# A change to a kernel

A Trainium2 kernel in raw Bass. Each change is traced through the code before it is run; then its result is given, and at the end why.

## The inputs

From the reference program:

~~~python
D_MODEL = 1024
BATCH = 1
SEQ = 512
DEPTH = 2
HALF = D_MODEL // 2
HGRN_HEADS = 4
HGRN_DIM = HALF // HGRN_HEADS
HGRN_CHUNK = 64
FOX_HEADS = 8
FOX_DIM = HALF // FOX_HEADS
LRU_WIDTH = HALF
LRU_BLOCKS = 8
LRU_BLOCK_DIM = LRU_WIDTH // LRU_BLOCKS
LRU_C = 8.0
CONV_WIDTH = 4
SB_HEADS = 8
SB_DIM = HALF // SB_HEADS
Q_BLOCK = 128
D_FF = -(-8 * D_MODEL // (3 * 256)) * 256
N_EVEN = (DEPTH + 1) // 2
N_ODD = DEPTH // 2
ALPHA = (2 * DEPTH) ** 0.25
BETA = (8 * DEPTH) ** -0.25
EVEN_IN = 7 * HALF + FOX_HEADS
ODD_IN = 2 * LRU_WIDTH + 3 * HALF
EPS = 1e-5
MLA_HEADS = 4
MLA_Q_LORA = 384
MLA_KV_LORA = 256
MLA_NOPE_DIM = 128
MLA_ROPE_DIM = 64
MLA_V_DIM = 128
MLA_WIDTH = MLA_HEADS * MLA_V_DIM
ROPE_THETA = 10000.0
MLSTM_HEADS = 4
MLSTM_HEAD_DIM = 64
MLSTM_WIDTH = MLSTM_HEADS * MLSTM_HEAD_DIM
MLSTM_CONV = 5
MLSTM_CHUNK = 64
FNET_GROUPS = 4
FNET_GROUP_DIM = 64
FNET_WIDTH = FNET_GROUPS * FNET_GROUP_DIM
MIX_WIDTH = MLA_WIDTH + MLSTM_WIDTH + FNET_WIDTH
def setup_inputs(seed=0):
    out = dict(first_inputs(seed))
    for name, value in second_inputs(seed + 1).items():
        if name != "x":
            out[name + "_2"] = value
    return out
def setup_inputs(seed=0):
    import zlib
    import numpy as np
    out = dict(_drawn_inputs(seed))
    spreads = {}
    factors = {'ev_fox_bf': 200.0,
     'hgrn_lb': 5.236,
     'ev_hgrn_norm_g': 8.0,
     'od_conv_b': 2.778,
     'od_gate_a_b': 8.0,
     'od_gate_x_b': 8.0,
     'ffn1_norm_2': 4.626,
     'mix_norm_2': 2.941,
     'mla_q_norm_2': 8.0,
     'mla_kv_norm_2': 8.0,
     'mlstm_conv_b_2': 3.094,
     'mlstm_i_bias_2': 8.0,
     'mlstm_head_norm_2': 22.623,
     'mlstm_skip_2': 8.0,
     'fnet_b_2': 14.085,
     'ffn2_norm_2': 6.132,
     'ple_gate_norm_2': 27.598,
     'ple_post_norm_2': 19.202,
     'final_norm_2': 21.867}
    for name, (base, spread) in spreads.items():
        noise = np.random.default_rng([zlib.crc32(name.encode()), seed]).standard_normal(out[name].shape)
        drawn = base * np.exp(spread * noise) if base else spread * noise
        out[name] = __import__('jax').numpy.asarray(drawn.astype(out[name].dtype))
    for name, factor in factors.items():
        out[name] = (out[name] * factor).astype(out[name].dtype)
    return out
~~~

## The kernel

This version passes the check below. Parts that the changes do not touch are left out, as marked.

~~~python
from collections import namedtuple
from contextlib import ExitStack, contextmanager
import numpy as np
import concourse.bass as bass
# ... lines 5 to 10 stand in the diff
AX = mybir.AxisListType
P = 128
T = 512
NB = T // P
D = 1024
DT = D // P
HALF_T = 4
# ... lines 18 to 23 left out
HEADS = 8
HD = 64
MLA_HEADS = 4
ML_HEADS = 4
LEVELS = 7
ALPHA = 4 ** 0.25
EPS = 1e-5
EPS_2 = 1e-6
NEG = -1e30
ROUND = 1.5 * 2.0 ** 23
def sbuf(nc, name, shape, dtype):
    return nc.sbuf_tensor(f"{name}_{nc.next_id()}", shape, dtype)
@contextmanager
def stage(nc, names):
    sems = [nc.alloc_semaphore(f"{n}_{nc.next_id()}") for n in names.split()]
    yield namedtuple("Stage", names)(*sems)
    nc.clear_and_free_semaphores(sems)
    nc.all_engine_barrier()
# ... lines 42 to 60 left out
        self.hi = ctx.enter_context(sbuf(nc, "w_high", [P, SPLIT_SLOTS, JOB], F32R))
        self.lo = ctx.enter_context(sbuf(nc, "w_low", [P, SPLIT_SLOTS, JOB], F32R))
# ... lines 63 to 108 left out
    def parts(self, off, u, c0, n=P):
# ... lines 110 to 117 left out
    def __init__(self, kind, src, tiles, gain=None, bias=None):
        self.kind, self.src, self.tiles, self.gain, self.bias = kind, src, tiles, gain, bias
# ... lines 120 to 215 left out
def linear_stage(nc, C, segments, source=None, stats=None):
# ... lines 217 to 235 left out
        def _(sp):
            W.fetch(sp, S, jobs)
# ... lines 238 to 315 left out
        def _(act):
            consume(act, "act", W.high)
            if stats:
                stats.end_act(nc, C, act, S)
        @block.vector
        def _(dve):
            nc.vector.sem_inc(S.evacuated, 4)
            if stats:
                stats.start_dve(nc, dve, S, h_sum)
            consume(dve, "dve", W.low)
            if stats:
                stats.end_dve(nc, C, dve, S)
        @block.gpsimd
        def _(pool):
            if stats:
                stats.start_pool(nc, pool, S, sq_sum)
            if source:
                source.on_pool(nc, C, pool, S, ring)
            if stats:
                repeat(pool, DT, lambda k, u: stats.tile_pool(nc, pool, S, k, u, squares, sq_sum))
# ... lines 336 to 338 left out
        self.kt, self.tiles, self.n, self.x0 = kt, tiles, n, x0
        self.off = 0
        self.done0 = 0
def feature(jobs, write, by, kt=DT, tiles=1, x0=0):
    return Segment("feature", jobs, write, by, kt, tiles, T, x0)
def token(jobs, write, by, kt, n, x0=0):
    return Segment("token", jobs, write, by, kt, 1, n, x0)
def to_tiles(nc, dst, first=0, tiles=1, scale=1.0):
    def write(act, S, k, u, t, psum):
        at = first + tiles * u + t + tiles * 4 * k
        return nc.scalar.activation(dst[:, bass.ds(at, 1), :], psum[:, :], ACT.Copy, scale=scale)
    return write
# ... lines 351 to 361 left out
def ffn_stage(nc, C, keep, scale, source=None, stats=None):
# ... lines 363 to 373 left out
            def _(sp):
                W.fetch(sp, S, jobs)
# ... lines 376 to 494 left out
        def _(act):
            for t in range(tiles):
                nc.scalar.copy(C.xhi[:, t, :], src[:, t, :]).then_inc(S.high, 1)
        @block.gpsimd
        def _(pool):
            for t in range(0, tiles, 2):
                pool.wait_ge(S.high, t + 1)
                nc.gpsimd.tensor_tensor(C.xlo[:, t, :], src[:, t, :], C.xhi[:, t, :].bitcast(F32),
                                        ALU.subtract).then_inc(S.low_even, 1)
        @block.vector
        def _(dve):
            for t in range(1, tiles, 2):
                dve.wait_ge(S.high, t + 1)
                nc.vector.tensor_tensor(C.xlo[:, t, :], src[:, t, :], C.xhi[:, t, :].bitcast(F32),
                                        ALU.subtract).then_inc(S.low_odd, 1)
def norm_stage(nc, C, src, tiles, gain, eps, bias=None, x0=0, split=True, out=None):
# ... lines 511 to 569 left out
            def _(pool):
                if split:
                    for t in range(0, tiles, 2):
                        pool.wait_ge(S.high, t + 1)
                        nc.gpsimd.tensor_tensor(C.xlo[:, x0 + t, :], dst[:, t, :],
                                                C.xhi[:, x0 + t, :].bitcast(F32),
                                                ALU.subtract).then_inc(S.low_even, 1)
# ... lines 577 to 582 left out
        def sb(name, shape):
            return ctx.enter_context(sbuf(nc, name, shape, F32))
        probs = sb("probs", [P, 2, T])
        probs_t = sb("probs_t", [P, 2, T])
        o_rows = sb("o_rows", [P, 2, HALF_T * P])
        top = sb("top", [P, n_units])
        bias = sb("exp_bias", [P, n_units])
        total = sb("total", [P, n_units])
# ... lines 591 to 679 left out
def hgrn_stage(nc, C, prj, kk, va):
    with ExitStack() as ctx:
        def sb(name, shape):
            return ctx.enter_context(sbuf(nc, name, shape, F32))
# ... lines 684 to 698 left out
        masks = sb("level_masks", [P, LEVELS, P])
# ... lines 700 to 706 left out
        with stage(nc, "fetched act_step dve_step lb_in lb_exp f_ready logs_ready b_ready diff_ready decay_ready "
# ... lines 708 to 710 left out
            def _(sp):
                sp.dma_start(masks[:, :, :], C.level_dram).then_inc(S.fetched, 16)
# ... lines 713 to 869 left out
            def _(pool):
# ... lines 871 to 881 left out
                for h in range(HALF_T):
# ... lines 883 to 893 left out
                    if h:
                        pool.wait_ge(S.o_done, h)
                    nc.gpsimd.tensor_tensor(qd[:, :], q[h], eb[:, :], ALU.mult).then_inc(S.q_ready, 1)
            @block.tensor
            def _(pe):
                pe.wait_ge(S.dve_step, 2 + 2 + 5 + HALF_T)
                for h in range(HALF_T):
                    for l in range(LEVELS + 1):
# ... lines 902 to 909 left out
                        for c in range(NB):
                            at = slice(c * P, (c + 1) * P)
# ... lines 912 to 914 left out
                        if l == 0:
# ... lines 916 to 921 left out
                            mm.then_inc(S.turned, 1)
# ... lines 923 to 935 left out
                    for c in range(NB):
                        at = slice(c * P, (c + 1) * P)
                        mm = nc.tensor.matmul(C.bank[6][:, at], va[:, c, h * P:(h + 1) * P], st[:, at],
                                              start=True, stop=c == 0)
                        if c:
                            mm = nc.tensor.matmul(C.bank[6][:, at], state[:, c - 1, :], qd[:, at],
                                                  start=False, stop=True)
                    mm.then_inc(S.o_done, 1)
# ... lines 944 to 971 stand in the diff
            return ctx.enter_context(sbuf(nc, name, shape, F32))
# ... lines 973 to 1004 stand in the diff
            return ctx.enter_context(sbuf(nc, name, shape, F32))
        wg = sb("gate_weights", [P, 8, P])
# ... lines 1007 to 1011 left out
        with stage(nc, "fetched lam_abs lam_exp act_step dve_step conv_done gates_done r_ready sp_ready "
                       "tanh_ready ratio_ready root_ready y_ready") as S, nc.Block() as block:
            @block.sync
            def _(sp):
                sp.dma_start(wg[:, :, :], gates).then_inc(S.fetched, 16)
            @block.tensor
            def _(pe):
                pe.wait_ge(S.fetched, 16)
                for t in range(HALF_T):
                    pe.wait_ge(S.conv_done, t + 1)
                    nc.tensor.matmul(C.bank[t][:, :], wg[:, t, :], xc[:, t, :], start=True, stop=True)
                    nc.tensor.matmul(C.bank[4 + t][:, :], wg[:, 4 + t, :], xc[:, t, :], start=True,
                                     stop=True).then_inc(S.gates_done, 1)
            @block.scalar
            def _(act):
                steps = 0
                nc.scalar.activation(lam[:, 0, :], C.par("lambda", 0, 4), ACT.Abs).then_inc(S.act_step, 1)
                act.wait_ge(S.act_step, 1)
                nc.scalar.activation(lam[:, 1, :], lam[:, 0, :], ACT.Exp, scale=-1.0).then_inc(S.lam_exp, 1)
                for t in range(HALF_T):
                    act.wait_ge(S.gates_done, t + 1)
                    nc.scalar.activation(rr[:, t, :], C.bank[t][:, :], ACT.Sigmoid,
                                         bias=C.par("gate_a_b", t)).then_inc(S.act_step, 1)
                    nc.scalar.activation(ii[:, t, :], C.bank[4 + t][:, :], ACT.Sigmoid,
                                         bias=C.par("gate_x_b", t)).then_inc(S.r_ready, 1)
                act.wait_ge(S.act_step, 1 + HALF_T)
                act.wait_ge(S.sp_ready, 1)
                for t in range(HALF_T):
                    nc.scalar.activation(aa[:, t, :], rr[:, t, :], ACT.Tanh,
                                         scale=lam[:, 4, t:t + 1]).then_inc(S.tanh_ready, 1)
# ... lines 1042 to 1045 left out
                for t in range(HALF_T):
                    nc.scalar.activation(aa[:, t, :], rr[:, t, :], ACT.Exp,
                                         scale=lam[:, 5, t:t + 1]).then_inc(S.act_step, 1)
# ... lines 1049 to 1097 left out
                                            ALU.mult).then_inc(S.y_ready, 1)
def stick_breaking_stage(nc, C, prj, v):
    widths = [T - b * P for b in range(NB)]
# ... lines 1101 to 1201 stand in the diff
            return ctx.enter_context(sbuf(nc, name, shape, F32))
        prj = sb("projections", [P, 16, T])
        v = sb("sb_v", [P, NB, T])
        linear_stage(nc, C, [feature(8, to_tiles(nc, prj), "act"),
                             feature(4, to_tiles(nc, prj, 8, 1, HD ** -0.5), "act"),
                             feature(4, to_tiles(nc, prj, 12), "act"),
# ... lines 1208 to 1212 left out
def rope_table_stage(nc, C):
# ... lines 1214 to 1218 left out
    with ExitStack() as ctx:
# ... lines 1220 to 1222 left out
        with stage(nc, "fetched dve_step sin_in cos_in done") as S, nc.Block() as block:
            @block.sync
            def _(sp):
                sp.dma_start(pos[:, :], C.pos_dram).then_inc(S.fetched, 16)
            @block.vector
            def _(dve):
# ... lines 1229 to 1233 left out
                dve.wait_ge(S.fetched, 16)
# ... lines 1235 to 1250 left out
            def _(act):
                act.wait_ge(S.sin_in, 1)
                nc.scalar.activation(C.sin[:, :], C.sin[:, :], ACT.Sin).then_inc(S.done, 1)
                act.wait_ge(S.cos_in, 1)
                nc.scalar.activation(C.cos[:, :], C.cos[:, :], ACT.Sin).then_inc(S.done, 1)
def rope_stage(nc, C, qr, prj, kr):
    with ExitStack() as ctx:
        cosx = ctx.enter_context(sbuf(nc, "x_cos", [P, 3, T], F32))
        with stage(nc, "k_copied turned cos_done sin_done roped") as S, nc.Block() as block:
            @block.scalar
            def _(act):
                nc.scalar.copy(kr[0:HD, :], prj[0:HD, 11, :]).then_inc(S.k_copied, 1)
                nc.scalar.copy(kr[HD:P, :], prj[0:HD, 11, :]).then_inc(S.k_copied, 1)
            @block.tensor
            def _(pe):
                for i, x in enumerate((qr[:, 0, :], qr[:, 1, :], kr[:, :])):
                    if i == 2:
                        pe.wait_ge(S.k_copied, 2)
                    nc.tensor.matmul(C.bank[i][:, :], C.rotate, x, start=True,
                                     stop=True).then_inc(S.turned, 1)
            @block.vector
            def _(dve):
                for i, x in enumerate((qr[:, 0, :], qr[:, 1, :], kr[:, :])):
# ... lines 1274 to 1276 left out
                    dve.wait_ge(S.turned, i + 1)
# ... lines 1278 to 1281 left out
def mla(nc, C, L, prj, mix):
    norm_stage(nc, C, prj[:, 0:3, :], 3, lambda t: C.par("q_norm", 3 * L + t), EPS_2)
    norm_stage(nc, C, prj[:, 3:5, :], 2, lambda t: C.par("kv_norm", 2 * L + t), EPS_2, x0=3)
    with ExitStack() as ctx:
        def sb(name, shape):
            return ctx.enter_context(sbuf(nc, name, shape, F32))
# ... lines 1288 to 1295 left out
        def scores(pe, bank, h, qb, keys):
            r = slice(HD * (h % 2), HD * (h % 2) + HD)
            at = slice(qb * P, (qb + 1) * P)
            nc.tensor.matmul(bank[:, :], qs[:, h, at], kn[:, h, :], start=True, stop=False)
            return nc.tensor.matmul(bank[:, :], qs[r, 4 + h // 2, at], kr[r, :], start=False, stop=True)
        softmax_attention_stage(nc, C, MLA_HEADS, P, scores, v, mix, 0, False, (P + HD) ** -0.5)
def mlstm(nc, C, L, prj, mv, mix):
    G = 2 * ML_HEADS
    with ExitStack() as ctx:
        def sb(name, shape):
            return ctx.enter_context(sbuf(nc, name, shape, F32))
# ... lines 1307 to 1313 stand in the diff
            return gates.enter_context(sbuf(nc, name, shape, F32))
        sw = held("small_weights", [P, 4, P])
        gi = held("i_pre", [G, T])
        lf = held("log_f", [G, T])
        gw = held("gate_work", [G, T])
# ... lines 1319 to 1326 stand in the diff
            @block.gpsimd
            def _(pool):
                nc.gpsimd.tensor_copy(v1[:, :, :, 0:HD], mv[:, :, :].rearrange(
                    "p b (h d) -> p b h d", d=HD)).then_inc(S.v_ready, 1)
                nc.gpsimd.memset(v1[:, :, :, HD:HD + 1], 1.0).then_inc(S.v_ready, 1)
            @block.scalar
            def _(act):
                nc.scalar.activation(gi[:, :], prj[64:64 + G, 11, :], ACT.Copy).then_inc(S.gates_in, 1)
                nc.scalar.activation(lf[:, :], prj[96:96 + G, 11, :], ACT.Copy).then_inc(S.gates_in, 1)
                act.wait_ge(S.dve_step, 2)
                nc.scalar.activation(gw[:, :], lf[:, :], ACT.Abs).then_inc(S.act_step, 1)
                act.wait_ge(S.act_step, 1)
                nc.scalar.activation(gw[:, :], gw[:, :], ACT.Exp, scale=-1.0).then_inc(S.act_step, 1)
                act.wait_ge(S.act_step, 2)
                nc.scalar.activation(gw[:, :], gw[:, :], ACT.Ln, bias=1.0).then_inc(S.log_ready, 1)
                act.wait_ge(S.conv_done, 2)
                nc.scalar.activation(xc[:, :, :], xc[:, :, :], ACT.Silu).then_inc(S.act_step, 1)
                act.wait_ge(S.mapped, 4)
# ... lines 1345 to 1350 stand in the diff
            @block.tensor
            def _(pe):
                pe.wait_ge(S.fetched, 16)
# ... lines 1354 to 1357 left out
                pe.wait_ge(S.scans_ready, 4)
# ... lines 1359 to 1365 left out
            def _(dve):
# ... lines 1367 to 1388 left out
                dve.wait_ge(S.log_ready, 1)
                chain(nc.vector.scalar_tensor_tensor(lf[:, :], lf[:, :], 0.0, gw[:, :], ALU.min, ALU.subtract))
                for d in range(2):
# ... lines 1392 to 1395 left out
                                                       ALU.add, ALU.max))
                    nc.vector.tensor_tensor(ga[:, d, :], fsum[:, d, :], gm[:, d, :],
# ... lines 1398 to 1403 stand in the diff
        gates.close()
        ww = sb("exp_weights", [P, 2, T])
        wt = sb("m_weights_t", [P, 2, NB, T])
# ... lines 1407 to 1409 left out
        with stage(nc, "dve_step products exp_done weighted summed den_abs added") as S, \
# ... lines 1411 to 1414 left out
            def _(pe):
                def numer(n):
# ... lines 1417 to 1427 left out
                    mm.then_inc(S.summed, 1)
                for n, (d, h) in enumerate(units):
                    r, t = slice(HD * (h % 2), HD * (h % 2) + HD), h // 2
                    for b in range(NB):
                        s = n * NB + b
                        if s >= 2:
                            pe.wait_ge(S.weighted, s - 1)
                        lo, hi = span(d, b)
# ... lines 1436 to 1444 stand in the diff
                        numer(n - 1)
                numer(len(units) - 1)
            @block.scalar
            def _(act):
                def magnitude(n):
                    act.wait_ge(S.summed, n + 1)
# ... lines 1451 to 1453 left out
                    nc.scalar.activation(den[:, n % 2, :], psum[:, :, HD], ACT.Abs).then_inc(S.den_abs, 1)
                for n, (d, h) in enumerate(units):
                    for b in range(NB):
                        s = n * NB + b
                        lo, hi = span(d, b)
# ... lines 1459 to 1461 left out
                        nc.scalar.activation(ww[:, s % 2, lo:hi], C.bank[2 + s % 2][:, lo:hi], ACT.Exp,
                                             bias=cols[:, 0, d, b, 4 * d + h:4 * d + h + 1]
                                             ).then_inc(S.exp_done, 1)
# ... lines 1465 to 1468 left out
            def _(dve):
# ... lines 1470 to 1492 left out
                for n, (d, h) in enumerate(units):
                    for b in range(NB):
                        s = n * NB + b
                        lo, hi = span(d, b)
                        dve.wait_ge(S.exp_done, s + 1)
# ... lines 1498 to 1519 left out
            def _(pe):
                pe.wait_ge(S.scaled, 1)
                for t in range(2):
                    for b in range(NB):
                        mm = nc.tensor.transpose(C.bank[t][:, b * P:(b + 1) * P],
                                                 hh[:, b, t * P:(t + 1) * P], C.ident)
                    mm.then_inc(S.turned, 1)
# ... lines 1527 to 1548 left out
        def sb(name, shape):
            return ctx.enter_context(sbuf(nc, name, shape, F32))
# ... lines 1551 to 1557 left out
            def _(sp):
                sp.dma_start(dft[:, :, :, :], C.dft_dram).then_inc(S.fetched, 16)
                sp.dma_start(fw[:, :, :], C.small_dram[:, 12 + 6 * L:14 + 6 * L, :]).then_inc(S.fetched, 16)
# ... lines 1561 to 1582 left out
            def _(dve):
                for b in range(NB):
                    dve.wait_ge(S.channels_done, b + 1)
                    nc.vector.tensor_copy(zc[:, b, :, :], C.bank[b][:, :].rearrange(
                        "p (g c) -> p g c", g=2)).then_inc(S.copied, 1)
# ... lines 1588 to 1600 left out
            def _(sp):
                sp.dma_start(p_t[:, :, :], C.p_dram[L, :, :, :]).then_inc(S.fetched, 16)
                sp.wait_ge(S.fetched, 16)
# ... lines 1604 to 1613 left out
                def _(pool):
                    for t in range(DT):
                        nc.gpsimd.tensor_tensor(gate[:, t, :], gate[:, t, :], e[:, t, :],
                                                ALU.mult).then_inc(S.gated, 1)
                @block.vector
                def _(dve):
                    for t in range(DT):
                        dve.wait_ge(S.gated, t + 1)
                        nc.vector.tensor_tensor(C.h[:, t, :], C.h[:, t, :], gate[:, t, :],
                                                ALU.add).then_inc(S.added, 1)
# ... lines 1624 to 1627 left out
    ffn_stage(nc, C, 1.0, 0.5, stats=Statistics("rms", EPS_2))
    with ExitStack() as ctx:
        def sb(name, shape):
            return ctx.enter_context(sbuf(nc, name, shape, F32))
        prj = sb("projections", [P, 12, T])
# ... lines 1633 to 1642 left out
    ffn_stage(nc, C, 1.0, 0.5, source=rms(C, "ffn2_norm", L), stats=Statistics("rms", EPS_2))
    ple_stages(nc, C, L)
def layer_norm(C, layer, which):
    at = 16 * layer + 8 * which
    return Input("layer", C.h, DT, gain=lambda t: C.par("ln_g", at + t),
                 bias=lambda t: C.par("ln_b", at + t))
class Core:
    pass
def program(nc, x, stream, params, consts, small, dft, levels, p, pos, out, sizes, param_at, const_at, upto=99):
    with ExitStack() as ctx:
        C = Core()
        C.bank = [ctx.enter_context(nc.psum_tensor(f"bank{i}", [P, T], F32)) for i in range(8)]
        C.h = ctx.enter_context(sbuf(nc, "h", [P, DT, T], F32))
# ... lines 1656 to 1662 stand in the diff
        C.par = lambda name, at=0, n=1: par[:, param_at[name] + at:param_at[name] + at + n]
# ... lines 1664 to 1690 stand in the diff
        stats = Statistics("layer", EPS)
        steps = [lambda: even_layer(nc, C),
# ... lines 1693 to 1703 left out
        with sbuf(nc, "result", [P, DT, T], F32) as res:
# ... lines 1705 to 1707 left out
            with stage(nc, "stored") as S, nc.Block() as block:
                @block.sync
                def _(sp):
                    sp.dma_start(out, src[:, :, :]).then_inc(S.stored, 16)
                    sp.wait_ge(S.stored, 16)
def feature_jobs(w, tiles=1, kt_job=None):
# ... lines 1714 to 1722 left out
def wide(w, at, width=P):
# ... lines 1724 to 1728 left out
    both = [j for pair in zip(feature_jobs(gate), feature_jobs(up)) for j in pair]
    return both + feature_jobs(down, kt_job=DOWN)
def pack_stream(i):
# ... lines 1732 to 1734 left out
    q, f, v, g, qb, kb, vb = cut
# ... lines 1736 to 1764 left out
def pack_params(i):
    def cols(v):
        return np.ascontiguousarray(v).reshape(-1, P).T
    G = 2 * ML_HEADS
# ... lines 1769 to 1774 left out
    parts = [("hgrn_lb", cols(i["hgrn_lb"])), ("hgrn_norm", cols(i["ev_hgrn_norm_g"])),
# ... lines 1776 to 1788 left out
def join(parts):
    at, n = {}, 0
    for name, a in parts:
        at[name] = n
        n += a.shape[1]
    return np.ascontiguousarray(np.concatenate([a for _, a in parts], axis=1)), at
def constants():
# ... lines 1796 to 1802 stand in the diff
    for m in range(P):
        if m % HD < half:
# ... lines 1805 to 1809 left out
    ang = 2 * np.pi * (np.outer(k, k) % HD) / HD
    two = np.eye(2)
    norm = (T * HD) ** -0.5
    parts.append(("dft_channels", np.concatenate([np.kron(two, np.cos(ang)), np.kron(two, np.sin(ang))], 1)))
    levels = np.zeros((P, LEVELS, P), np.float32)
# ... lines 1815 to 1824 stand in the diff
    dft = dft.reshape(2, NB, P, T).transpose(2, 0, 1, 3)
    con, at = join([(n, np.asarray(a, np.float32)) for n, a in parts])
    return con, at, levels, np.ascontiguousarray(dft.astype(np.float32))
def pack_small(i):
# ... lines 1829 to 1833 left out
    parts = [pairs(i["od_gate_a_w"][0]), pairs(i["od_gate_x_w"][0])]
# ... lines 1835 to 1839 left out
def pack(inputs):
# ... lines 1841 to 1843 left out
    consts, const_at, levels, dft = constants()
# ... lines 1845 to 1862 left out
~~~

## The check

Each version is built for the chip and then run in the instruction-level simulator with its race detector on. The run must end, and the outputs must be finite and agree with the reference within bounds. A version can fail by a data race, a semaphore race, a deadlock, NaN or inf, wrong values, a read of memory that it has not written, or a refusal by the build. The simulator fills memory that was never written with NaN and refuses most reads of bytes that still belong to an earlier tile. The race detector takes semaphore waits and drains, with what follows from them, as order. Queue order serves between TensorE's matmuls and transposes, except in the row-tile case below; on another engine it does not order a compute instruction's write after an earlier compute instruction's read, whatever the distance. It also counts as data races, when nothing orders them, two engines on one PSUM bank and 32-partition quadrant, reads included; two matmuls from different row tiles of one tiling mode into one bank and quadrant; and two Pool instructions in which different Q7 cores both read or both write the same 16 partitions, the cores being counted from each operand's start partition. A wait on an engine's compute instruction covers its earlier compute instructions. Most reads of SBUF or PSUM bytes last written under another tensor's name are refused, padding included.

## Change 1, to the kernel above

~~~diff
--- before.py
+++ after.py
@@ -5,6 +5,7 @@
 from concourse import mybir
 F32 = mybir.dt.float32
 F32R = mybir.dt.float32r
+BF16 = mybir.dt.bfloat16
 I32 = mybir.dt.int32
 ACT = mybir.ActivationFunctionType
 ALU = mybir.AluOpType
@@ -944,28 +945,33 @@
                     pe.wait_ge(S.squared, h + 1)
                     nc.tensor.matmul(C.bank[7][:, :], C.ones, norm[:, :], start=True,
                                      stop=True).then_inc(S.var, 1)
-def fox_decay_stage(nc, C, f, c, work):
-    with stage(nc, "biased mag expd logd low summed") as S, nc.Block() as block:
+def fox_decay_stage(nc, C, f, c_hi, c_lo, work):
+    c = work[0:HEADS, 1, :]
+    with stage(nc, "biased mag expd logd low summed high_ready split") as S, nc.Block() as block:
         @block.vector
         def _(dve):
             nc.vector.tensor_scalar(f, f, C.par("fox_bf")[0:HEADS, :], None, ALU.add).then_inc(S.biased, 1)
             dve.wait_ge(S.logd, 1)
-            nc.vector.scalar_tensor_tensor(c, f, 0.0, work[0:HEADS, :], ALU.min,
+            nc.vector.scalar_tensor_tensor(c, f, 0.0, work[0:HEADS, 0, :], ALU.min,
                                            ALU.subtract).then_inc(S.low, 1)
             dve.wait_ge(S.low, 1)
             nc.vector.tensor_scalar(c, c, -1.0, None, ALU.mult).then_inc(S.low, 1)
             dve.wait_ge(S.low, 2)
             nc.vector.tensor_tensor_scan(c, C.ones_row, c, 0.0, ALU.mult,
                                          ALU.add).then_inc(S.summed, 1)
+            dve.wait_ge(S.high_ready, 1)
+            nc.vector.tensor_tensor(c_lo[:, :], c, c_hi[:, :].bitcast(F32), ALU.subtract).then_inc(S.split, 1)
         @block.scalar
         def _(act):
             act.wait_ge(S.biased, 1)
-            w = work[0:HEADS, :]
+            w = work[0:HEADS, 0, :]
             nc.scalar.activation(w, f, ACT.Abs).then_inc(S.mag, 1)
             act.wait_ge(S.mag, 1)
             nc.scalar.activation(w, w, ACT.Exp, scale=-1.0).then_inc(S.expd, 1)
             act.wait_ge(S.expd, 1)
             nc.scalar.activation(w, w, ACT.Ln, bias=1.0).then_inc(S.logd, 1)
+            act.wait_ge(S.summed, 1)
+            nc.scalar.copy(c_hi[:, :], c).then_inc(S.high_ready, 1)
 def even_layer(nc, C):
     with ExitStack() as ctx:
         def sb(name, shape):
@@ -973,32 +979,28 @@
         prj = sb("projections", [P, 21, T])
         va = sb("hgrn_v", [P, NB, T])
         vb = sb("fox_v", [P, NB, T])
-        linear_stage(nc, C, [feature(21, to_tiles(nc, prj), "act"),
+        linear_stage(nc, C, [feature(12, to_tiles(nc, prj), "act"),
+                             feature(4, to_tiles(nc, prj, 12, 1, HD ** -0.5), "act"),
+                             feature(5, to_tiles(nc, prj, 16), "act"),
                              token(4, to_token_rows(nc, va), "dve", 2, T),
                              token(4, to_token_rows(nc, vb), "dve", 2, T)],
                      source=Input("plain", C.h, DT))
         with sbuf(nc, "hgrn_k", [P, HALF_T, T], F32) as kk:
             hgrn_stage(nc, C, prj, kk, va)
-        with sbuf(nc, "fox_c", [HEADS, T], F32) as c, sbuf(nc, "fox_w", [HEADS, T], F32) as w:
-            fox_decay_stage(nc, C, prj[0:HEADS, 20, :], c[:, :], w)
+        with sbuf(nc, "fox_w", [HEADS, 2, T], F32) as w, sbuf(nc, "fox_c_high", [HEADS, T], F32R) as c_hi, \
+                sbuf(nc, "fox_c_low", [HEADS, T], F32R) as c_lo:
+            fox_decay_stage(nc, C, prj[0:HEADS, 20, :], c_hi, c_lo, w)
             def scores(pe, bank, h, qb, keys):
                 r, t = slice(HD * (h % 2), HD * (h % 2) + HD), h // 2
                 nc.tensor.matmul(bank[:, 0:keys], prj[r, 12 + t, qb * P:(qb + 1) * P],
                                  prj[r, 16 + t, 0:keys], start=True, stop=False)
-                nc.tensor.matmul(bank[:, 0:keys], C.pick[:, h, :], c[:, 0:keys],
-                                 start=False, stop=False)
-                return nc.tensor.matmul(bank[:, qb * P:keys], C.ident, C.mask_after,
+                for part in (c_hi, c_lo):
+                    nc.tensor.matmul(bank[:, 0:keys], C.pick(h), part[:, 0:keys], start=False, stop=False)
+                return nc.tensor.matmul(bank[:, qb * P:keys], C.ident_bf, C.mask_after,
                                         start=False, stop=True)
-            scale_stage(nc, C, prj, 12, 4, HD ** -0.5)
             softmax_attention_stage(nc, C, HEADS, HD, scores, vb, prj, 4, True, 1.0)
         linear_stage(nc, C, [feature(DT, residual(nc, C, ALPHA, 1.0), "dve")],
                      source=Input("plain", prj, DT), stats=Statistics("layer", EPS))
-def scale_stage(nc, C, x, t0, tiles, scale):
-    with stage(nc, "scaled") as S, nc.Block() as block:
-        @block.vector
-        def _(dve):
-            nc.vector.tensor_scalar(x[:, t0:t0 + tiles, :], x[:, t0:t0 + tiles, :], scale, None,
-                                    ALU.mult).then_inc(S.scaled, 1)
 def lru_stage(nc, C, prj, gates):
     with ExitStack() as ctx:
         def sb(name, shape):
@@ -1101,101 +1103,135 @@
     at = [sum(widths[:b]) for b in range(NB)]
     total = sum(widths)
     place = [(0, 0), (1, 0), (2, 0), (2, widths[2])]
-    spans = [(0, 0, widths[0]), (1, at[1], widths[1]), (2, at[2], widths[2] + widths[3])]
+    pieces = [(2, at[2], widths[2] + widths[3], (3, 2)), (1, at[1], widths[1], (1,)), (0, at[0], widths[0], (0,))]
     with ExitStack() as ctx:
-        def sb(name, shape):
-            return ctx.enter_context(sbuf(nc, name, shape, F32))
-        mag = sb("magnitude", [P, total])
-        sp_ = sb("softplus", [P, total])
-        wt = sb("weights_t", [P, total])
-        o_rows = sb("o_rows", [P, NB, T])
-        with stage(nc, "z_done mag_ready exp_ready log_ready soft_ready sp_masked r_done w_ready o_done "
-                       "o_copied turned turned_used") as S, nc.Block() as block:
+        def sb(name, shape, dtype=F32):
+            return ctx.enter_context(sbuf(nc, name, shape, dtype))
+        soft = sb("softplus", [P, 2, total])
+        hi = sb("softplus_high", [P, total], F32R)
+        lo = sb("softplus_low", [P, total], F32R)
+        wt = sb("weights_t", [P, 2, total])
+        minus = sb("minus_triangle_and_ones", [P, 2, P], F32R)
+        with stage(nc, "minus_set z_done mag_ready exp_done log_done soft_ready sp_masked high_ready "
+                       "low_ready r_done w_ready o_done o_copied") as S, nc.Block() as block:
+            def bank(h, i):
+                return C.bank[3 * (h % 2) + i]
             @block.tensor
             def _(pe):
-                def z(h, b, bank, col, stop):
+                def z(h):
                     r, t = slice(HD * (h % 2), HD * (h % 2) + HD), h // 2
-                    return nc.tensor.matmul(bank[:, col:col + widths[b]],
-                                            prj[r, 12 + t, b * P:(b + 1) * P], prj[r, 8 + t, b * P:],
-                                            start=True, stop=stop)
-                for h in range(HEADS):
-                    if h:
-                        pe.wait_ge(S.soft_ready, 3 * h)
-                    for b in range(NB):
-                        mm = z(h, b, C.bank[place[b][0]], place[b][1], True)
-                    mm.then_inc(S.z_done, 1)
-                    pe.wait_ge(S.sp_masked, NB * (h + 1))
-                    if h:
-                        pe.wait_ge(S.w_ready, 3 * h)
-                    for b in range(NB):
-                        bank, col = C.bank[3 + place[b][0]], place[b][1]
-                        z(h, b, bank, col, False)
-                        nc.tensor.matmul(bank[:, col:col + widths[b]], C.minus_from,
-                                         sp_[:, at[b]:at[b] + widths[b]], start=False, stop=False)
-                        for j in range(b + 1, NB):
-                            nc.tensor.matmul(bank[:, col + widths[b] - widths[j]:col + widths[b]],
-                                             C.minus_ones, sp_[:, at[j]:at[j] + widths[j]],
-                                             start=False, stop=False)
-                        mm = nc.tensor.matmul(bank[:, col:col + P], C.ident, C.mask_upto,
-                                              start=False, stop=True)
-                    mm.then_inc(S.r_done, 1)
+                    if h >= 2:
+                        pe.wait_ge(S.w_ready, 3 * (h - 1))
+                    for i, a, n, blocks in pieces:
+                        for b in blocks:
+                            col = place[b][1]
+                            mm = nc.tensor.matmul(bank(h, i)[:, col:col + widths[b]],
+                                                  prj[r, 12 + t, b * P:(b + 1) * P], prj[r, 8 + t, b * P:],
+                                                  start=True, stop=True)
+                        mm.then_inc(S.z_done, 1)
+                def less_r(h):
+                    for m, (i, a, n, blocks) in enumerate(pieces):
+                        pe.wait_ge(S.low_ready, 3 * h + m + 1)
+                        for b in blocks:
+                            col, end = place[b][1], place[b][1] + widths[b]
+                            for part in (hi, lo):
+                                nc.tensor.matmul(bank(h, i)[:, col:end], minus[:, 0, :],
+                                                 part[:, at[b]:at[b] + widths[b]], start=False, stop=False,
+                                                 skip_group_check=True)
+                                for j in range(b + 1, NB):
+                                    nc.tensor.matmul(bank(h, i)[:, end - widths[j]:end], minus[:, 1, :],
+                                                     part[:, at[j]:at[j] + widths[j]],
+                                                     start=False, stop=False, skip_group_check=True)
+                            mm = nc.tensor.matmul(bank(h, i)[:, col:col + P], C.ident_bf, C.mask_upto,
+                                                  start=False, stop=True, skip_group_check=True)
+                        mm.then_inc(S.r_done, 1)
+                def weigh(h):
                     pe.wait_ge(S.w_ready, 3 * (h + 1))
                     if h >= 2:
                         pe.wait_ge(S.o_copied, h - 1)
-                    for qb in range(NB):
-                        for b in range(qb + 1):
-                            mm = nc.tensor.matmul(C.bank[6 + h % 2][:, qb * HD:(qb + 1) * HD],
-                                                  wt[:, at[b] + (qb - b) * P:at[b] + (qb - b + 1) * P],
-                                                  v[:, b, h * HD:(h + 1) * HD], start=b == 0, stop=b == qb)
+                    for b in range(NB):
+                        mm = nc.tensor.matmul(C.bank[6 + h % 2][:, b * P:], v[:, b, h // 2 * P:(h // 2 + 1) * P],
+                                              wt[:, h % 2, at[b]:at[b] + widths[b]], start=b == 0,
+                                              stop=b == NB - 1)
                     mm.then_inc(S.o_done, 1)
-                pe.wait_ge(S.o_copied, HEADS)
-                for qb in range(NB):
-                    for f in range(HALF_T):
-                        mm = nc.tensor.transpose(C.bank[qb][:, f * P:(f + 1) * P],
-                                                 o_rows[:, qb, f * P:(f + 1) * P], C.ident)
-                    mm.then_inc(S.turned, 1)
+                z(0)
+                pe.wait_ge(S.minus_set, 2)
+                for h in range(HEADS):
+                    if h + 1 < HEADS:
+                        z(h + 1)
+                    less_r(h)
+                    if h:
+                        weigh(h - 1)
+                weigh(HEADS - 1)
             @block.scalar
             def _(act):
+                nc.scalar.copy(minus[:, 0, :], C.minus_from).then_inc(S.minus_set, 1)
+                nc.scalar.copy(minus[:, 1, :], C.minus_ones).then_inc(S.minus_set, 1)
+                def log_term(h):
+                    for m, (i, a, n, blocks) in enumerate(pieces):
+                        act.wait_ge(S.mag_ready, 3 * h + m + 1)
+                        nc.scalar.activation(soft[:, h % 2, a:a + n], soft[:, h % 2, a:a + n],
+                                             ACT.Exp).then_inc(S.exp_done, 1)
+                    for m, (i, a, n, blocks) in enumerate(pieces):
+                        act.wait_ge(S.exp_done, 3 * h + m + 1)
+                        nc.scalar.activation(soft[:, h % 2, a:a + n], soft[:, h % 2, a:a + n], ACT.Ln,
+                                             bias=1.0).then_inc(S.log_done, 1)
+                log_term(0)
                 for h in range(HEADS):
-                    act.wait_ge(S.z_done, h + 1)
-                    if h:
-                        act.wait_ge(S.sp_masked, NB * h)
-                    for i, (bank, a, n) in enumerate(spans):
-                        nc.scalar.activation(mag[:, a:a + n], C.bank[bank][:, 0:n],
-                                             ACT.Abs).then_inc(S.mag_ready, 1)
-                    act.wait_ge(S.mag_ready, 3 * (h + 1))
-                    nc.scalar.activation(mag[:, :], mag[:, :], ACT.Exp, scale=-1.0).then_inc(S.exp_ready, 1)
-                    act.wait_ge(S.exp_ready, h + 1)
-                    nc.scalar.activation(mag[:, :], mag[:, :], ACT.Ln, bias=1.0).then_inc(S.log_ready, 1)
-                    act.wait_ge(S.r_done, h + 1)
-                    if h:
-                        act.wait_ge(S.o_done, h)
-                    for i, (bank, a, n) in enumerate(spans):
-                        nc.scalar.activation(wt[:, a:a + n], C.bank[3 + bank][:, 0:n],
+                    for m, (i, a, n, blocks) in enumerate(pieces):
+                        act.wait_ge(S.sp_masked, NB * h + (2, 3, 4)[m])
+                        if h:
+                            act.wait_ge(S.r_done, 3 * h)
+                        nc.scalar.copy(hi[:, a:a + n], soft[:, h % 2, a:a + n]).then_inc(S.high_ready, 1)
+                    if h + 1 < HEADS:
+                        log_term(h + 1)
+                    for m, (i, a, n, blocks) in enumerate(pieces):
+                        act.wait_ge(S.r_done, 3 * h + m + 1)
+                        if h >= 2:
+                            act.wait_ge(S.o_done, h - 1)
+                        nc.scalar.activation(wt[:, h % 2, a:a + n], bank(h, i)[:, 0:n],
                                              ACT.Exp).then_inc(S.w_ready, 1)
-                for qb in range(NB):
-                    act.wait_ge(S.turned, qb + 1)
-                    nc.scalar.copy(prj[:, 4:8, qb * P:(qb + 1) * P],
-                                   C.bank[qb][:, :].rearrange("p (f q) -> p f q", q=P)
-                                   ).then_inc(S.turned_used, 1)
             @block.vector
             def _(dve):
+                def minus_magnitude(h):
+                    if h >= 2:
+                        dve.wait_ge(S.low_ready, 3 * (h - 1))
+                    for m, (i, a, n, blocks) in enumerate(pieces):
+                        dve.wait_ge(S.z_done, 3 * h + m + 1)
+                        z = bank(h, i)[:, 0:n]
+                        nc.vector.scalar_tensor_tensor(soft[:, h % 2, a:a + n], z, -1.0, z, ALU.mult,
+                                                       ALU.min).then_inc(S.mag_ready, 1)
+                def copy_out(h):
+                    r = slice(HD * (h % 2), HD * (h % 2) + HD)
+                    dve.wait_ge(S.o_done, h + 1)
+                    nc.vector.tensor_copy(prj[r, 4 + h // 2, :], C.bank[6 + h % 2][r, :]).then_inc(S.o_copied, 1)
+                minus_magnitude(0)
                 for h in range(HEADS):
-                    dve.wait_ge(S.log_ready, h + 1)
+                    for m, (i, a, n, blocks) in enumerate(pieces):
+                        dve.wait_ge(S.log_done, 3 * h + m + 1)
+                        nc.vector.scalar_tensor_tensor(soft[:, h % 2, a:a + n], bank(h, i)[:, 0:n], 0.0,
+                                                       soft[:, h % 2, a:a + n], ALU.max,
+                                                       ALU.add).then_inc(S.soft_ready, 1)
+                    for m, (i, a, n, blocks) in enumerate(pieces):
+                        dve.wait_ge(S.high_ready, 3 * h + m + 1)
+                        if h:
+                            dve.wait_ge(S.r_done, 3 * h)
+                        nc.vector.tensor_tensor(lo[:, a:a + n], soft[:, h % 2, a:a + n],
+                                                hi[:, a:a + n].bitcast(F32), ALU.subtract).then_inc(S.low_ready, 1)
+                    if h + 1 < HEADS:
+                        minus_magnitude(h + 1)
                     if h:
-                        dve.wait_ge(S.r_done, h)
-                    for i, (bank, a, n) in enumerate(spans):
-                        nc.vector.scalar_tensor_tensor(sp_[:, a:a + n], C.bank[bank][:, 0:n], 0.0,
-                                                       mag[:, a:a + n], ALU.max,
-                                                       ALU.add).then_inc(S.soft_ready, 1)
-                    dve.wait_ge(S.soft_ready, 3 * (h + 1))
-                    for b in range(NB):
-                        nc.vector.tensor_tensor(sp_[:, at[b]:at[b] + P], sp_[:, at[b]:at[b] + P],
-                                                C.keep_before, ALU.mult).then_inc(S.sp_masked, 1)
-                    dve.wait_ge(S.o_done, h + 1)
-                    nc.vector.tensor_copy(o_rows[:, :, h * HD:(h + 1) * HD],
-                                          C.bank[6 + h % 2][:, 0:NB * HD].rearrange(
-                                              "p (q d) -> p q d", d=HD)).then_inc(S.o_copied, 1)
+                        copy_out(h - 1)
+                copy_out(HEADS - 1)
+            @block.gpsimd
+            def _(pool):
+                for h in range(HEADS):
+                    for m, (i, a, n, blocks) in enumerate(pieces):
+                        pool.wait_ge(S.soft_ready, 3 * h + m + 1)
+                        for b in blocks:
+                            diag = soft[:, h % 2, at[b]:at[b] + P]
+                            nc.gpsimd.tensor_tensor(diag, diag, C.keep_before,
+                                                    ALU.mult).then_inc(S.sp_masked, 1)
 def odd_layer(nc, C, source):
     with ExitStack() as ctx:
         def sb(name, shape):
@@ -1307,7 +1343,8 @@
         xc = sb("m_conv", [P, 2, T])
         qk = sb("m_qk", [P, 4, T])
         v1 = sb("m_v1", [P, NB, ML_HEADS, HD + 1])
-        ga = sb("f_less_m", [G, 2, T])
+        ga_hi = ctx.enter_context(sbuf(nc, "f_less_m_high", [G, 2, T], F32R))
+        ga_lo = ctx.enter_context(sbuf(nc, "f_less_m_low", [G, 2, T], F32R))
         cols = sb("gate_columns", [P, 2, 2, NB, G])
         gates = ctx.enter_context(ExitStack())
         def held(name, shape):
@@ -1319,8 +1356,9 @@
         fsum = held("f_sum", [G, 2, T])
         gm = held("stabilizer", [G, 2, T])
         gc = held("i_less_f", [G, 2, T])
+        ga = held("f_less_m", [G, 2, T])
         with stage(nc, "fetched act_step conv_done mapped gates_in dve_step scans_ready col_turned "
-                       "cols_ready v_ready log_ready") as S, nc.Block() as block:
+                       "cols_ready v_ready log_ready high_ready split") as S, nc.Block() as block:
             @block.sync
             def _(sp):
                 sp.dma_start(sw[:, :, :], C.small_dram[:, 8 + 6 * L:12 + 6 * L, :]).then_inc(S.fetched, 16)
@@ -1345,6 +1383,8 @@
                 for i in range(4):
                     nc.scalar.activation(qk[:, i, :], C.bank[i][:, :], ACT.Copy,
                                          scale=HD ** -0.5 if i < 2 else 1.0).then_inc(S.act_step, 1)
+                act.wait_ge(S.scans_ready, 4)
+                nc.scalar.copy(ga_hi[:, :, :], ga[:, :, :]).then_inc(S.high_ready, 1)
                 act.wait_ge(S.col_turned, 1)
                 nc.scalar.activation(cols[:, 1, :, :, :], C.bank[5][:, 0:2 * NB * G].rearrange(
                     "p (d b g) -> p d b g", d=2, g=G), ACT.Exp, scale=-1.0).then_inc(S.cols_ready, 1)
@@ -1398,6 +1438,9 @@
                                             ALU.subtract).then_inc(S.scans_ready, 1)
                     nc.vector.tensor_tensor(gc[:, d, :], gi[:, :], fsum[:, d, :],
                                             ALU.subtract).then_inc(S.scans_ready, 1)
+                dve.wait_ge(S.high_ready, 1)
+                nc.vector.tensor_tensor(ga_lo[:, :, :], ga[:, :, :], ga_hi[:, :, :].bitcast(F32),
+                                        ALU.subtract).then_inc(S.split, 1)
                 dve.wait_ge(S.col_turned, 1)
                 nc.vector.tensor_copy(cols[:, 0, :, :, :], C.bank[4][:, 0:2 * NB * G].rearrange(
                     "p (d b g) -> p d b g", d=2, g=G)).then_inc(S.cols_ready, 1)
@@ -1436,9 +1479,10 @@
                         key = slice(b * P, (b + 1) * P)
                         nc.tensor.matmul(C.bank[s % 2][:, lo:hi], qk[r, 2 + t, key], qk[r, t, lo:hi],
                                          start=True, stop=True)
-                        nc.tensor.matmul(C.bank[2 + s % 2][:, lo:hi], C.pick[:, 4 * d + h, :],
-                                         ga[:, d, lo:hi], start=True, stop=False)
-                        nc.tensor.matmul(C.bank[2 + s % 2][:, key], C.ident,
+                        for part in (ga_hi, ga_lo):
+                            nc.tensor.matmul(C.bank[2 + s % 2][:, lo:hi], C.pick(4 * d + h),
+                                             part[:, d, lo:hi], start=part is ga_hi, stop=False)
+                        nc.tensor.matmul(C.bank[2 + s % 2][:, key], C.ident_bf,
                                          C.mask_after if d else C.mask_under,
                                          start=False, stop=True).then_inc(S.products, 1)
                     if n:
@@ -1656,7 +1700,7 @@
         C.xhi = ctx.enter_context(sbuf(nc, "x_high", [P, DT, T], F32R))
         C.xlo = ctx.enter_context(sbuf(nc, "x_low", [P, DT, T], F32R))
         par = ctx.enter_context(sbuf(nc, "params", [P, params.shape[1]], F32))
-        con = ctx.enter_context(sbuf(nc, "consts", [P, consts.shape[1]], F32))
+        con = ctx.enter_context(sbuf(nc, "consts", [P, consts.shape[1] - 3 * P], F32))
         eps = ctx.enter_context(sbuf(nc, "eps", [P, 2], F32))
         C.eps = {EPS: eps[:, 0:1], EPS_2: eps[:, 1:2]}
         C.small_dram, C.dft_dram, C.level_dram, C.p_dram, C.pos_dram = small, dft, levels, p, pos
@@ -1664,27 +1708,37 @@
         def const(name, n=P):
             return con[:, const_at[name]:const_at[name] + n]
         C.ident, C.ones, C.minus_ones = const("ident"), const("ones"), const("minus_ones")
-        C.mask_after, C.mask_under, C.mask_upto = const("mask_after"), const("mask_under"), const("mask_upto")
         C.minus_from, C.keep_before, C.rotate = const("minus_from"), const("keep_before"), const("rotate")
         C.dft_channels = const("dft_channels", 2 * P)
         C.ones_row = C.ones[0:8, 0:1].to_broadcast([8, T])
-        C.pick = const("pick", 8 * P)[0:8, :].rearrange("p (h n) -> p h n", n=P)
+        con_bf = ctx.enter_context(sbuf(nc, "consts_bf", [P, 4, P], BF16))
+        C.mask_after, C.mask_under, C.mask_upto, C.ident_bf = (con_bf[:, n, :] for n in range(4))
+        ident_r = ctx.enter_context(sbuf(nc, "ident_r", [8, 8], F32R))
+        C.pick = lambda h: ident_r[:, h:h + 1].to_broadcast([8, P])
         C.W = WeightStream(nc, ctx, stream, sizes)
         C.rstd = ctx.enter_context(sbuf(nc, "rstd", [P, T], F32))
         first_block = ctx.enter_context(ExitStack())
         C.mean = first_block.enter_context(sbuf(nc, "mean", [P, T], F32))
-        with stage(nc, "fetched set") as S, nc.Block() as block:
+        with sbuf(nc, "masks", [P, 3, P], F32) as masks, stage(nc, "fetched consts_in set") as S, \
+                nc.Block() as block:
             @block.sync
             def _(sp):
+                n = consts.shape[1] - 3 * P
+                sp.dma_start(con[:, :], consts[:, 0:n]).then_inc(S.consts_in, 16)
+                sp.dma_start(masks[:, :, :], consts[:, n:].rearrange("p (a b) -> p a b", b=P)
+                             ).then_inc(S.consts_in, 16)
                 sp.dma_start(C.h[:, :, :], x).then_inc(S.fetched, 16)
                 C.W.fetch_first(sp)
                 sp.dma_start(par[:, :], params).then_inc(S.fetched, 16)
-                sp.dma_start(con[:, :], consts).then_inc(S.fetched, 16)
-                sp.wait_ge(S.fetched, 48)
+                sp.wait_ge(S.fetched, 32)
             @block.vector
             def _(dve):
                 nc.vector.memset(eps[:, 0:1], EPS).then_inc(S.set, 1)
                 nc.vector.memset(eps[:, 1:2], EPS_2).then_inc(S.set, 1)
+                dve.wait_ge(S.consts_in, 32)
+                nc.vector.tensor_copy(con_bf[:, 0:3, :], masks[:, :, :]).then_inc(S.set, 1)
+                nc.vector.tensor_copy(C.ident_bf, C.ident).then_inc(S.set, 1)
+                nc.vector.tensor_copy(ident_r[:, :], C.ident[0:8, 0:8]).then_inc(S.set, 1)
         def last_layer_norm():
             norm_stage(nc, C, C.h, DT, lambda t: C.par("ln_g", 24 + t), EPS,
                        bias=lambda t: C.par("ln_b", 24 + t), split=False)
@@ -1796,7 +1850,6 @@
     r, c = np.mgrid[0:P, 0:P]
     one = np.ones((P, P))
     parts = [("ident", r == c), ("ones", one), ("minus_ones", -one),
-             ("mask_after", NEG * (c > r)), ("mask_under", NEG * (c < r)), ("mask_upto", NEG * (c <= r)),
              ("minus_from", -1.0 * (r >= c)), ("keep_before", c > r)]
     half = HD // 2
     rot = np.zeros((P, P))
@@ -1815,10 +1868,7 @@
     for l in range(1, LEVELS + 1):
         m = 2 ** (LEVELS - l)
         levels[:, l - 1] = (r // (2 * m) == c // (2 * m)) & (r % (2 * m) < m) & (c % (2 * m) >= m)
-    pick = np.zeros((P, 8, P))
-    for h in range(8):
-        pick[h, h] = 1
-    parts.append(("pick", pick.reshape(P, -1)))
+    parts += [("mask_after", NEG * (c > r)), ("mask_under", NEG * (c < r)), ("mask_upto", NEG * (c <= r))]
     t = np.arange(T)
     ang = 2 * np.pi * (np.outer(t, t) % T) / T
     dft = np.stack([np.cos(ang), -np.sin(ang)]) * norm
~~~

### Trace

1. Hunks in order.
 - Imports: BF16.
 - `fox_decay_stage`: `c` moves to `work[0:HEADS, 1, :]`; new `c_hi`, `c_lo` (F32R); new semaphores `high_ready`, `split`.
 - `even_layer`: the 21-tile segment becomes 12+4+5 with a scale on tiles 12 to 15; `scale_stage` goes; scores use `C.pick(h)`, `c_hi`, `c_lo`, `C.ident_bf`.
 - `stick_breaking_stage`: rewritten; banks 0-2 and 3-5 alternate by head, 6-7 hold outputs; new `soft`, `hi`, `lo`, `minus`; `wt` gets a second slot; Pool joins.
 - `mlstm`: `ga` moves to the short-lived stack, `ga_hi`/`ga_lo` are added, and the pick matmul is doubled.
 - `program`: `con` loses 3*P columns; `masks`, `con_bf`, `ident_r`, `consts_in` are added.
 - `constants`: the masks go last and `pick` goes.

2. Fox decay. ACT's `nc.scalar.copy(c_hi[:, :], c)` waits `S.summed` 1, after the scan. DVE's subtraction waits `S.high_ready` 1, which follows that copy and hence the scan. Slot 0 of `work` holds the magnitude and slot 1 holds `c`, so they do not overlap. `split` is unwaited inside, but PE reads `c_lo` only after the stage's barrier. Closed.

3. Even layer scale. Tiles 12..15 receive 64^-0.5 = 1/8 at evacuation, and the removed stage multiplied the same four tiles. First indices are 0, 12 and 16, with 12+4+5 = 21 jobs in unchanged order. The body of `consume` is left out; the odd layer already passes several feature segments of different scale.

4. Fox scores. Is the pick legal and right? `ident_r[:, h:h+1].to_broadcast([8, P])` gives stationary [8, 128] with row k equal to ident[k, h], so the product is row h of `part`. Both operands are F32R on partitions 0..7; the identity and mask are both BF16. The first matmul starts columns 0:keys, and the later ones accumulate inside that range. Closed.

5. Constants. The DRAM tail is appended as after, under, upto; `con_bf[:, n, :]` names them in that order, with ident at 3. DVE waits `consts_in` 32, the full count of two 16s, before reading `masks` and `C.ident`. `fetched` keeps two DMAs here, `x` and `params`, and waits 32. `fetch_first` is left out, but the old total of 48 equals the three printed DMAs, so it adds nothing to `fetched`. `masks` is freed after the stage exits. Closed.

6. mLSTM. `scans_ready` counts two per direction, so 4 covers both. ACT copies `ga_hi` after 4, and DVE subtracts after `high_ready` 1. ACT's earlier `log_ready` feeds the scans, so there is no cycle. `ga` dies at `gates.close()`, and the later stage reads only `ga_hi` and `ga_lo`. `start=part is ga_hi` opens the group once over lo:hi; `ga_lo` and the mask add. Closed.

7. Stick-breaking progress. PE runs z(0), z(1), less_r(0), z(2), less_r(1), weigh(0), z(3) and so on. z(2) waits `w_ready` 3, given by ACT at the end of trip 0 after log_term(1), which of PE's work needs nothing later than z(1). DVE's minus_magnitude(2) needs z(2), then copy_out(0) needs weigh(0), which needs `low_ready` 6, already produced. In trip 7 there is no z(8); weigh(6) waits `o_copied` 5 and weigh(7) waits 6, from copies that precede. No cycle appears.

8. Stick-breaking reuse.
 - `soft` slot: minus_magnitude(h) waits `low_ready` 3(h-1), which covers head h-2's subtraction and, through `high_ready`, ACT's read.
 - `hi`, `lo`: rewritten after `r_done` 3h, when PE has read head h-1.
 - `wt`: rewritten after `o_done` h-1, which is head h-2.
 - Pool marks 2, 3, 4 per head, matching ACT's `(2, 3, 4)[m]`.
 - Banks: less_r(h) follows `low_ready`, itself after DVE's reads of that head's banks; ACT's weight read follows `r_done`; z(h+2) follows `w_ready`. Banks 6-7 are guarded by `o_done` and `o_copied`.
 - Row tiles: bank 3*(h%2)+i sees only heads of one parity, so the K=64 matmuls keep one row tile.
 No race found.

9. Operands of `nc.vector.scalar_tensor_tensor(soft[...], z, -1.0, z, ALU.mult, ALU.min)`. Here `z = bank(h, i)[:, 0:n]`, so both tensor inputs are in PSUM. The Trainium skill (PSUM) states that a VectorE instruction may take at most one tensor input from PSUM, and that trn2 reads the second as zeros with no error. The result would then be min(-z, 0): for z = -1 this gives 0 instead of -1, and softplus becomes ln 2 = 0.693 instead of 0.313. On the chip this is wrong. Whether the builder refuses it or the simulator models it is not shown, so this fault alone leaves the form open.

10. Accumulation in the shared bank. widths = 512, 384, 256, 128; place puts block 2 at bank 2 columns 0:256 and block 3 at bank 2 columns 256:384. Piece 0 is `(2, at[2], 384, (3, 2))`, so z(0) issues block 3 with `start=True` on columns 256:384, then block 2 with `start=True` on 0:256 of the same bank and all four quadrants. Do block 3's written-bits survive? The Trainium skill (PSUM) says a starting matmul clears the bits of the whole 2 KiB bank over its quadrants, keeping the data. So after z(0) the bits are set on 0:256 and clear on 256:384, while the data still holds z.

11. What follows in less_r(0), m = 0, b = 3: col = 256, end = 384. The first matmul, `minus[:, 0, :]` with `hi[:, 1152:1280]`, has `start=False`. The bits are clear, so it overwrites z with the negative softplus sum and sets the bits. The `lo` matmul and the mask add to that. The final bank holds -R + mask without z, and ACT's Exp yields exp(-R) rather than exp(z - R). Block 2 keeps its bits and is right; banks 0 and 1 have a single start each. `skip_group_check=True` sets aside a group check and restores no bits. The removed code finished each block's accumulation before the next block's start, so the clear did no harm there.

12. Reach of the fault. It repeats in every head (bank 2 for even, bank 5 for odd), for keys and queries 384..511. DVE reads z before the overwrite, so softplus is unaffected and R stays a non-negative sum; exp(-R) is at most 1 and masked entries become 0. Values stay finite. The weights enter `weigh` and then `prj[r, 4 + h // 2, :]`, so the last 128 positions lose the factor exp(z) on their diagonal block.

13. The output product itself: block 0 starts all 512 columns of bank 6 or 7, blocks 1..3 accumulate on `b * P:`, and the proper 64 partitions are copied. Sound.

14. Space. Stick-breaking was 3*5120 + 8192 = 23552 bytes and becomes 10240 + 5120 + 5120 + 10240 + 1024 = 31744. The constants give back 5632 - 1056 = 4576, so net growth there is 3616. The whole total cannot be formed from the printed lines.

15. Weighing. The cleared written-bits of block 3 are certain on every schedule and finite. The two-PSUM operand also gives wrong values if modelled, with a build refusal the chief alternative. A small z could in principle hide the first fault inside the bounds, but a lost exp(z) in all eight heads is unlikely to. The forecast is wrong values.

Verdict before the run: it gives wrong values (chance of passing: 9 in 100).

### Result

The version was refused by the build.

~~~text
AssertionError: scalar_tensor_tensor: in0 and in1 cannot both be in PSUM; an instruction reads at most one non-scalar input from PSUM (copy one to SBUF first)
  line 1246, in odd_layer: stick_breaking_stage(nc, C, prj, v)
  line 1194, in stick_breaking_stage: @block.vector
  line 1208, in _: minus_magnitude(0)
  line 1202, in minus_magnitude: nc.vector.scalar_tensor_tensor(soft[:, h % 2, a:a + n], z, -1.0, z, ALU.mult,
~~~

## Trying a fix

Step 9 found the refused form: lines 1208 and 1202 reach `minus_magnitude(0)`, whose `in0` and `in1` are both `z` in PSUM. The negated value needs an SBUF copy first. Steps 10 and 11 hold too, so block 2's second bank-wide start must also go.

~~~diff
--- before.py
+++ after.py
@@ -1113,5 +1113,5 @@
         wt = sb("weights_t", [P, 2, total])
         minus = sb("minus_triangle_and_ones", [P, 2, P], F32R)
-        with stage(nc, "minus_set z_done mag_ready exp_done log_done soft_ready sp_masked high_ready "
+        with stage(nc, "minus_set z_done negated mag_ready exp_done log_done soft_ready sp_masked high_ready "
                        "low_ready r_done w_ready o_done o_copied") as S, nc.Block() as block:
             def bank(h, i):
@@ -1128,5 +1128,6 @@
                             mm = nc.tensor.matmul(bank(h, i)[:, col:col + widths[b]],
                                                   prj[r, 12 + t, b * P:(b + 1) * P], prj[r, 8 + t, b * P:],
-                                                  start=True, stop=True)
+                                                  start=b == blocks[0], stop=True,
+                                                  skip_group_check=b != blocks[0])
                         mm.then_inc(S.z_done, 1)
                 def less_r(h):
@@ -1200,6 +1201,9 @@
                         dve.wait_ge(S.z_done, 3 * h + m + 1)
                         z = bank(h, i)[:, 0:n]
-                        nc.vector.scalar_tensor_tensor(soft[:, h % 2, a:a + n], z, -1.0, z, ALU.mult,
-                                                       ALU.min).then_inc(S.mag_ready, 1)
+                        nc.vector.tensor_scalar(soft[:, h % 2, a:a + n], z, -1.0, None,
+                                                ALU.mult).then_inc(S.negated, 1)
+                        dve.wait_ge(S.negated, 3 * h + m + 1)
+                        nc.vector.scalar_tensor_tensor(soft[:, h % 2, a:a + n], soft[:, h % 2, a:a + n], 1.0, z,
+                                                       ALU.mult, ALU.min).then_inc(S.mag_ready, 1)
                 def copy_out(h):
                     r = slice(HD * (h % 2), HD * (h % 2) + HD)
~~~

Each vector instruction now reads one PSUM tensor, and `negated` rises once per piece, matching `3 * h + m + 1`. Block 3 alone clears the shared bank; block 2 finds clear bits, overwrites its own columns and sets them, so both later accumulate. One semaphore and no space are added. The later group check, already set aside in `less_r`, is set aside for block 2 as packing. Unbuilt code after this stage, mLSTM included, remains the main risk. Chance of passing: 72 in 100.

The patched version passed the check.

The run confirms that the patched kernel builds and passes; it was not run on a chip. The operand split cures the refusal, and gives up the single-instruction magnitude. No run tested the start-flag hunk alone; its need rests on the printed code and the written-bits rule of steps 10 and 11. "Each vector instruction now reads one PSUM tensor": at most one, since the `lo` subtraction reads none.

## Why change 1 failed

The Trainium skill's PSUM page allows a VectorE instruction at most one tensor input from PSUM, and the builder asserts the same of this instruction. A repeated operand counts twice. Before the change ScalarE formed the magnitude with `ACT.Abs` from one bank input, and the vector instruction paired that bank with `mag` in SBUF. The later `ALU.max`, `ALU.add` instruction keeps this form, with `soft` as its second tensor.

On a chip. The build refuses this version, so no program exists and nothing reaches a chip.

The trace in hindsight. Step 9 found the deciding line and the rule, but then wrote "this fault alone leaves the form open", and step 15 ranked it under the cleared bits. A statically illegal operand can be refused while the instruction is created, before any value exists. That the builder checks this rule was not printed; ranking by what is met first pointed to a refusal by the build.

Steps 10 to 12 named a second fault, block 2's `start=True` in the bank of block 3. The first run stopped before it, and the patched version mends it together with the operand. No run shows it alone.

Step 9's example is right: for z = -1 the correct softplus is 0.313, against 0.693. Step 14's sums also recount: 31744 - 23552 - 4576 = 3616.

To carry over. For each VectorE instruction that a change adds or alters, count the tensor inputs in PSUM, a repeated operand included and pointer scalars left out. Weigh a broken operand rule as a likely build refusal ahead of any fault in the computed values.
